# A change to a kernel

A Trainium2 kernel in raw Bass. Each change is traced through the code before it is run; then its result is given, and at the end why.

## The inputs

From the reference program:

~~~python
D_MODEL = 1024
BATCH = 1
SEQ = 2048
DEPTH = 2
DEC_BATCH = 8
DEC_SEQ = 8
PAST_LEN = 8192
PAGE_SIZE = 128
ATTN_HEADS = 8
KV_HEADS = 2
HEAD_DIM = 64
Q_PER_KV = ATTN_HEADS // KV_HEADS
ATTN_WIDTH = ATTN_HEADS * HEAD_DIM
KV_WIDTH = KV_HEADS * HEAD_DIM
WINDOW = 128
ROPE_THETA = 10000.0
HG_HEADS = 4
HG_DK = 128
HG_DV = 128
HG_KW = HG_HEADS * HG_DK
HG_VW = HG_HEADS * HG_DV
HG_CHUNK = 64
MIX_WIDTH = ATTN_WIDTH + HG_VW
IN_COLS = 2 * ATTN_WIDTH + 2 * KV_WIDTH + 2 * HG_KW + 2 * HG_VW
PLE_DIM = 256
DN_ALPHA = (2 * DEPTH) ** 0.25
DN_BETA = (8 * DEPTH) ** -0.25
NORM_EPS = 1e-5
NEG_INF = -1e30
kernel_name = 'hymba_swa_sink_hgrn2_deepnorm_decode_step'
_drawn_inputs = setup_inputs
def setup_inputs(seed: int = 0) -> dict:
    key = jax.random.key(seed)
    ks = jax.random.split(key, 20)
    cache_w = min(WINDOW, PAST_LEN)
    f32 = jnp.float32
    col_scale = jnp.concatenate([
        jnp.ones((ATTN_WIDTH + KV_WIDTH,), f32),
        jnp.full((KV_WIDTH,), DN_BETA, f32),
        jnp.ones((ATTN_WIDTH + 2 * HG_KW,), f32),
        jnp.full((HG_VW,), DN_BETA, f32),
        jnp.ones((HG_VW,), f32)])
    w_in = jax.random.normal(ks[7], (DEPTH, D_MODEL, IN_COLS), f32) * D_MODEL ** -0.5 * col_scale
    return {
        'x_prompt': jax.random.normal(ks[0], (BATCH, SEQ, D_MODEL), f32),
        'x_sample': jax.random.normal(ks[1], (DEC_BATCH, DEC_SEQ, D_MODEL), f32),
        'cache_k_win': jax.random.normal(ks[2], (DEPTH, DEC_BATCH, cache_w, KV_HEADS, HEAD_DIM), f32),
        'cache_v_win': jax.random.normal(ks[3], (DEPTH, DEC_BATCH, cache_w, KV_HEADS, HEAD_DIM), f32),
        'state_hgrn': 0.3 * jax.random.normal(ks[4], (DEPTH, DEC_BATCH, HG_HEADS, HG_DK, HG_DV), f32),
        'p_prompt': jax.random.normal(ks[5], (DEPTH, BATCH, SEQ, PLE_DIM), f32),
        'p_sample': jax.random.normal(ks[6], (DEPTH, DEC_BATCH, DEC_SEQ, PLE_DIM), f32),
        'w_in': w_in,
        'attn_sinks': 0.5 * jax.random.normal(ks[8], (DEPTH, ATTN_HEADS), f32),
        'attn_norm_g': 1.0 + 0.02 * jax.random.normal(ks[9], (DEPTH, ATTN_WIDTH), f32),
        'hg_lb_logits': 0.5 * jax.random.normal(ks[10], (DEPTH, HG_KW), f32),
        'hg_norm_g': 1.0 + 0.02 * jax.random.normal(ks[11], (DEPTH, HG_VW), f32),
        'w_out': jax.random.normal(ks[12], (DEPTH, MIX_WIDTH, D_MODEL), f32) * MIX_WIDTH ** -0.5 * DN_BETA,
        'ln_g': 1.0 + 0.02 * jax.random.normal(ks[13], (DEPTH, D_MODEL), f32),
        'ln_b': 0.02 * jax.random.normal(ks[14], (DEPTH, D_MODEL), f32),
        'w_ple_proj': jax.random.normal(ks[15], (DEPTH, PLE_DIM, D_MODEL), f32) * PLE_DIM ** -0.5,
        'w_ple_gate': jax.random.normal(ks[16], (DEPTH, D_MODEL, D_MODEL), f32) * D_MODEL ** -0.5,
    }
def setup_inputs(seed=0):
    import zlib
    import numpy as np
    out = dict(_drawn_inputs(seed))
    spreads = {}
    factors = {'attn_sinks': 8.0, 'attn_norm_g': 8.0, 'hg_norm_g': 8.0}
    for name, (base, spread) in spreads.items():
        noise = np.random.default_rng([zlib.crc32(name.encode()), seed]).standard_normal(out[name].shape)
        drawn = base * np.exp(spread * noise) if base else spread * noise
        out[name] = __import__('jax').numpy.asarray(drawn.astype(out[name].dtype))
    for name, factor in factors.items():
        out[name] = (out[name] * factor).astype(out[name].dtype)
    return out
~~~

## The kernel

This version passes the check below. Parts that the changes do not touch are left out, as marked.

~~~python
from contextlib import ExitStack
import numpy as np
import concourse.bass as bass
from concourse import mybir
F32 = mybir.dt.float32
F32R = mybir.dt.float32r
BF16 = mybir.dt.bfloat16
I32 = mybir.dt.int32
ALU = mybir.AluOpType
ACT = mybir.ActivationFunctionType
AX = mybir.AxisListType
P = 128
DEPTH = 2
D = 1024
KC = D // P
SEQ = 2048
DEC_BATCH, DEC_SEQ = 8, 8
DEC = DEC_BATCH * DEC_SEQ
NT = SEQ // P + 1
PAIRS = (NT - 1) // 2
PAST = 8192
HEADS, KV, HD = 8, 2, 64
HALF = HD // 2
AW, KVW = HEADS * HD, KV * HD
QK = AW + KVW
WIN = 128
GH, DK = 4, 128
GW = GH * DK
A_COLS = 2 * AW + 2 * KVW
R_COLS = 4 * GW
# ... lines 31 to 34 left out
NEG = -1e30
SCALE = HD ** -0.5
TINY = 2.0 ** -60
LEVELS = (64, 32, 16, 8, 4, 2, 1)
NEAR = 32
# ... lines 40 to 45 stand in the diff
    A_done act_abs act_exp act_ln blend bounds_done kc_in const_dve const_exp const_in
    den_done diag_ps ends_exp ends_prod exp_done gains_in gap_done gap_exp gap_ln gate_done gate_ps
    hT_ps h_done h_high h_low k_exp kcT_ps kcT_sb khT_ps khT_sb khx_done kx_done level_exp
    level_mm level_prod level_sub level_took ln_in logf_done lsig_done m_high m_in m_split max_done
# ... lines 50 to 56 stand in the diff
"""
class Signal:
    def __init__(self, sem, begun=0):
        self.sem, self.begun = sem, begun
    def at(self, value):
        return self.sem, value + self.begun
def following_phase(S, counts):
    return {n: Signal(signal.sem, signal.begun + counts.get(n, 0)) for n, signal in S.items()}
def wait(eng, signal, value):
    if not isinstance(value, int) or value > 0:
        eng.wait_ge(*signal.at(value))
def wait_apart(eng, passed, signal, value):
    eng.wait_ge(*signal.at(value))
# ... lines 70 to 72 left out
def token_tile(n):
    return (n - 1) % NT if isinstance(n, int) else n - 1
def semaphores(nc, ctx, names):
    return {n: Signal(ctx.enter_context(nc.semaphore(n))) for n in names.split()}
# ... lines 77 to 84 left out
ATTENTION_COUNTS = {
    **counted(NT, "x_split x_high z_kv z_q z_g rope_mul rope_sum v_copied v_moved qkT_ps qkT_sb scores_done pv_done squared"),
    **counted(NT, "ms_done rstd_done scaled gate_done tanh_done gT_ps uT_out"),
    **counted(NT - 1, "attnT_done summed ssq_ps"),
# ... lines 89 to 95 stand in the diff
    **counted(NT, "x_split x_high z_q z_f z_g z_v zqf_sb qf_ps act_abs act_exp act_ln qT_sb lsig_done kx_done bounds_done gap_done"),
    **counted(NT, "gap_exp gap_ln logf_done sum_done sig_done gate_done k_exp v_copied khx_done ends_exp ends_prod near_done"),
    **counted(NT, "A_done khT_ps khT_sb diag_ps o_done update_ps squared ms_done rstd_done normed u_done uT_ps uT_out state_done"),
    **counted(len(LEVELS) * (NT - 1) + len(DEC_LEVELS), "level_sub level_exp level_prod level_mm level_took"),
    **counted(DEC_BATCH, "rows_done sd_mm sd_done sd_read"), **counted(1, "dec_sum late_done low_read"), "zeroed": 3,
    **counted(96, "sd_in0 sd_in1"), **counted(32, "sd_in2 sd_in3"), "sd_st0": 80, "sd_st1": 64, "mix_st2": 16 * NT,
    "x_in0": 16 * (NT - 1), "x_in1": 16, "w_high": KC, "w_split": KC}
OUTPUT_COUNTS = {
    **counted(NT, "m_high m_split mix_ps p_high p_split summed stats_done var_done ve_done rstd_done scaled h_done hT_ps"),
    **counted(NT, "h_high h_low gate_ps tanh_done ple_ps blend y_done"),
    **counted(16 * NT, "m_in row_in p_in"), "ln_in": 32, "y_st0": 16 * (PAIRS + 1), "y_st1": 16 * PAIRS,
    "yT_sb": NT, "yT_st": 64 * NT,
    "hT_ps": 3, "h_turned": NT - 3, "h_moved": 256 * (NT - 3)}
class Weights:
    def __init__(self, nc, name, chunks, cols, arrived, counts, rows, gain=lambda c: None, beside=(), apart=0):
        shape = [P, chunks, cols]
        self.chunks, self.arrived, self.counts, self.rows, self.gain = chunks, arrived, counts, rows, gain
        self.apart = apart
        if apart:
            self.sections = []
            with ExitStack() as space:
                for k, size in enumerate((apart, chunks - apart)):
                    shape = [P, size, cols]
                    with nc.sbuf_tensor(f"{name}_whole{k}", shape, F32) as whole:
                        pass
                    self.sections.append((whole, *(space.enter_context(nc.sbuf_tensor(f"{name}_{n}{k}", shape, F32R))
                                                   for n in ("low", "high"))))
            return
        with nc.sbuf_tensor(name + "_whole", shape, F32) as self.whole:
            pass
        with ExitStack() as space:
            self.low = space.enter_context(nc.sbuf_tensor(name + "_low", shape, F32R))
            self.high = space.enter_context(nc.sbuf_tensor(name + "_high", shape, F32R))
            self.beside = {n: space.enter_context(nc.sbuf_tensor(name + "_" + n, shape, dt)) for n, shape, dt in beside}
# ... lines 130 to 134 left out
    def parts(self, first, last):
        (_, low, high), start = (self.sections[0], 0) if last <= self.apart else (self.sections[1], self.apart)
        return high[:, first - start:last - start, :], low[:, first - start:last - start, :]
    def load_part(self, sp, dram, layer, c, part):
        _, low, high = self.of(c)
        to = (high, low)[part]
# ... lines 141 to 147 left out
    def load(self, sp, dram, layer, first, last):
        for c in range(first, last):
            sp.dma_start(self.of(c)[0], self.rows(dram, layer, c)).then_inc(self.arrived[c], 16)
    def round(self, act, S, layer, c):
        act.wait_ge(self.arrived[c], self.counts(c, layer))
        whole, _, high = self.of(c)
        act.activation(high, whole, ACT.Copy,
                       scale=1.0 if self.gain(c) is None else self.gain(c)).then_inc(S["w_high"].sem, 1)
    def remainder(self, eng, S, c):
        whole, low, high = self.of(c)
        high = high.bitcast(F32)
        split = S["w_split"].sem
        eng.wait_ge(*S["w_high"].at(c + 1))
        if self.gain(c) is None:
            eng.tensor_tensor(low, whole, high, ALU.subtract).then_inc(split, 1)
        else:
            eng.scalar_tensor_tensor(out=low, in0=whole, scalar=self.gain(c), in1=high, op0=ALU.mult,
                                     op1=ALU.subtract).then_inc(split, 1)
# ... lines 166 to 173 left out
class RecurrenceLead:
    def __init__(self, nc, layer, dram, S, weights, raw):
        with nc.psum_tensor(f"r{layer}_Z", [P, 2048], F32) as self.Z:
            pass
        self.raw = raw
        self.layer, self.dram, self.S, self.weights = layer, dram, S, weights
        self.xh, self.xl = ([weights.beside[f"{n}{k}"] for k in range(2)] for n in ("xh", "xl"))
        self.columns = {"q": slice(0, GW), "f": slice(GW, 2 * GW), "v": slice(2 * GW, 3 * GW), "g": slice(3 * GW, 4 * GW)}
        self.banks = {"q": self.Z[:, 0:512], "f": self.Z[:, 512:1024], "g": self.Z[:, 1024:1536], "v": self.Z[:, 1536:2048]}
        self.done = {"q": S["z_q"], "f": S["z_f"], "v": S["z_v"], "g": S["z_g"]}
    def load_x(self, sp, n):
        S = self.S
        sp.dma_start(self.raw[n][:, :, :], self.dram["xT0" if self.layer == 0 else "xT1"][token_tile(n)])\
            .then_inc((S["x_in0"], S["x_in1"])[n].sem, 16)
    def split_high(self, act, n):
        S = self.S
# ... lines 190 to 196 left out
    def split_low(self, eng, n):
        S = self.S
        eng.wait_ge(*S["x_high"].at(n + 1))
        if n == 0:
            for q in range(4):
                part = eng.tensor_tensor(quarter(self.xl[0][:, :, :], q), strided(self.raw[0][:, :, :], q),
                                         quarter(self.xh[0][:, :, :].bitcast(F32), q), ALU.subtract)
        else:
            part = eng.tensor_tensor(self.xl[n][:, :, :], self.raw[n][:, :, :], self.xh[n][:, :, :].bitcast(F32), ALU.subtract)
        part.then_inc(S["x_split"].sem, 1)
    def project_high(self, pe, whats, c):
        S, w = self.S, self.weights
# ... lines 209 to 216 left out
        S, w = self.S, self.weights
# ... lines 218 to 222 left out
class OutputLead:
    def __init__(self, nc, layer, dram, S, weights, second):
        with nc.psum_tensor(f"o{layer}_MX", [P, D], F32) as self.MX, nc.psum_tensor(f"o{layer}_HT", [P, D], F32) as self.HT:
            pass
        with ExitStack() as space:
            def sb(name, shape, dt=F32):
                return space.enter_context(nc.sbuf_tensor(f"o{layer}_" + name, shape, dt))
            self.mraw = sb("mraw", [P, KC, P])
            mh, ml = (sb(f"{n}0", [P, KC, P], F32R) for n in ("mh", "ml"))
            self.hh = sb("hh", [P, KC, P], F32R)
            with nc.sbuf_tensor(f"o{layer}_hT", [P, KC, P], F32) as self.hT:
                pass
            self.hl = sb("hl", [P, KC, P], F32R)
            self.stats, self.mv, self.rstd, self.ve = sb("stats", [P, 2, 6]), sb("mv", [P, 2]), sb("rstd", [P, 1]), sb("ve", [P, 1])
            self.yT = sb("yT", [P, KC, P])
            sb("between", [P, 24])
            self.xrow, self.ln_g, self.ln_b = sb("xrow", [P, D]), sb("ln_g", [P, D]), sb("ln_b", [P, D])
            self.mh, self.ml = ([a, sb(f"{n}1", [P, KC, P], F32R)] for n, a in (("mh", mh), ("ml", ml)))
            self.hb = [sb(f"hb{k}", [P, D]) for k in range(2)]
            self.th = sb("th", [P, D])
            sb("gates", [P, 640])
            self.praw, self.ph, self.pl = sb("praw", [P, PC, P]), sb("ph", [P, PC, P], F32R), sb("pl", [P, PC, P], F32R)
        self.layer, self.dram, self.S, self.weights = layer, dram, S, weights
        raw1, high1, low1 = second
        self.raw, self.high, self.low = (self.mraw, raw1), (mh, high1), (ml, low1)
# ... lines 248 to 253 left out
    def load_norm(self, sp):
        for to, name in ((self.ln_g, "ln_g"), (self.ln_b, "ln_b")):
            sp.dma_start(to[:, :], self.dram[name][self.layer].partition_broadcast(P)).then_inc(self.S["ln_in"].sem, 16)
    def split_high(self, act, n):
        act.wait_ge(*self.S["m_in"].at(16 * n + 16))
        wait(act, self.S["mix_ps"], n - 1)
        act.activation(self.high[n % 2][:, :, :], self.raw[n % 2][:, :, :], ACT.Copy).then_inc(self.S["m_high"].sem, 1)
    def split_low(self, pool, n):
        pool.wait_ge(*self.S["m_high"].at(n + 1))
        wait(pool, self.S["mix_ps"], n - 1)
# ... lines 264 to 272 left out
    def mix(self, pe, n, c):
        S, w = self.S, self.weights
# ... lines 275 to 277 left out
        high, low = w.parts(0, KC)
        for half in (slice(0, 512), slice(512, 1024)):
            mm = split_products(pe, (self.MX, self.HT)[n][:, half], self.high[n], self.low[n], high[:, :, half],
                                low[:, :, half], (c,), c == 0, c == KC - 1)
# ... lines 282 to 292 stand in the diff
        for c in range(first, last):
            self.weights.round(act, self.S, self.layer, c)
    def remainder(self, dve, first, last):
        for c in range(first, last):
            self.weights.remainder(dve, self.S, c)
    def split_high(self, act, raw):
        act.wait_ge(*self.S["x_in0"].at(16))
        act.activation(self.xh[:, :, :], raw[:, :, :], ACT.Copy).then_inc(self.S["x_high"].sem, 1)
    def split_low(self, dve, raw):
# ... lines 302 to 308 stand in the diff
            return ctx.enter_context(nc.sbuf_tensor(f"a{layer}_" + name, shape, dt))
        def ps(name, cols):
            return ctx.enter_context(nc.psum_tensor(f"a{layer}_" + name, [P, cols], F32))
        near = weights.beside
        xraw, xh, xl = ([near[f"{n}{k}"] for k in range(2)] for n in ("xraw", "xh", "xl"))
        probs, pT, kc, vc, kcT = (near[n] for n in ("probs", "pT", "kc", "vc", "kcT"))
# ... lines 315 to 320 left out
        attnT, squared, per_row = sb("attnT", [P, 4, P]), sb("squared", [P, 4, P]), sb("per_row", [P, P])
        u = sb("u", [P, AW])
        ones = sb("ones", [P, 1])
        ssq, ms, rstd = sb("ssq", [P, 1]), sb("ms", [P, 1]), sb("rstd", [P, 1])
        gate = [sb(f"gate{k}", [P, AW]) for k in range(2)]
# ... lines 326 to 332 stand in the diff
        so = sb("so", [P, 4, HD])
        ahead, never = sb("ahead", [P, P]), sb("never", [P, P])
# ... lines 335 to 346 left out
        own, before = slice(P, 2 * P), slice(0, P)
        part, part_high, part_low = (weights.beside[n] for n in ("part", "part_high", "part_low"))
        @block.sync
        def _(sp):
            def load_part(c):
                sp.dma_start(part[:, :], parts(dram, layer, c)).then_inc(S["part_in"].sem, 16)
            def exchange_part(c):
                sp.wait_ge(*S["w_split"].at(KC + c + 1))
                for i, of in enumerate((part_high, part_low)):
                    sp.dma_start(dram["w_parts"][layer, i, c], of[:, :].bitcast(F32)).then_inc(S["part_st"].sem, 16)
                if c + 1 < PARTS:
                    load_part(c + 1)
            def load_x(j, k):
                n = 2 * j + k
                wait(sp, S["x_split"], n - 1)
                sp.dma_start(xraw[k][:, :, :], dram["xT0" if layer == 0 else "xT1"][token_tile(n)])\
                        .then_inc((S["x_in0"], S["x_in1"])[k].sem, 16)
            def store_mix(j, k):
                n = 2 * j + k
                sp.wait_ge(*S["uT_out"].at(n + 1))
                for s in range(KV):
                    for e in range(2):
                        of, to = slice(HD * s, HD * s + HD), slice(HD * e, HD * e + HD)
                        sp.dma_start(dram["mixT"][n - 1, to, 2 * s:2 * s + 2, :], mixT[k][of, e::2, :])\
                            .then_inc((S["mix_st0"], S["mix_st1"])[k].sem, 16)
# ... lines 372 to 388 stand in the diff
            sp.wait_ge(*S["rope_sum"].at(1))
            sp.wait_ge(*S["v_moved"].at(1))
            for b in range(DEC_BATCH):
                rows = slice(b * DEC_SEQ, (b + 1) * DEC_SEQ)
                sp.dma_start(vn[:, b, :], v[0][rows, :]).then_inc(S["vn_in"].sem, 16)
# ... lines 394 to 396 left out
            for c in range(4):
                for g in range(4):
                    b = 4 * (c % 2) + g
                    to = dram["regroup"][b * DEC_SEQ:(b + 1) * DEC_SEQ, (c // 2) * 256:(c // 2 + 1) * 256]
                    sp.dma_start(to.rearrange("t (h d) -> h t d", h=4), so[32 * g:32 * g + 32, c, :])\
# ... lines 402 to 407 stand in the diff
                sp.dma_start(dram["mixT"][NT - 1, :, c, :], mixT[0][:, c, :]).then_inc(S["mix_st0"].sem, 16)
            sp.dma_start(C["gains"][:, 0:KC, 0], dram["gains"][layer]).then_inc(S["gains_in"].sem, 16)
            load_part(0)
            for j in range(1, PAIRS - 1):
                load_x(j + 1, 1)
                exchange_part(3 * (j - 1))
                store_mix(j - 1, 1)
                load_x(j + 2, 0)
# ... lines 416 to 418 left out
            sp.wait_ge(*S["x_split"].at(NT))
# ... lines 420 to 424 left out
            sp.wait_ge(*lead.S["x_split"].at(1))
# ... lines 426 to 434 left out
            sp.wait_ge(*S["win_st"].at(16 * (2 + 2 * DEC_BATCH + 3)))
            sp.wait_ge(*S["mix_st0"].at(64 * (PAIRS + 1)))
            sp.wait_ge(*S["mix_st1"].at(64 * PAIRS))
            sp.wait_ge(*S["part_st"].at(32 * PARTS))
        @block.gpsimd
        def _(pool):
            def split_low(j, k):
# ... lines 442 to 444 left out
                pool.tensor_tensor(xl[k][:, :, :], xraw[k][:, :, :], xh[k][:, :, :].bitcast(F32),
                                   ALU.subtract).then_inc(S["x_split"].sem, 1)
            def rope_sum(j, k):
# ... lines 448 to 450 left out
                if isinstance(n, int) and n == 1:
                    pool.wait_ge(*S["win_st"].at(16 * (2 + 2 * DEC_BATCH)))
                pool.tensor_tensor(qk[:, :], by_cos[:, :], by_sin[:, :], ALU.add).then_inc(S["rope_sum"].sem, 1)
            def root(j, k):
                n = 2 * j + k
                wait(pool, S["scaled"], n)
                pool.wait_ge(*S["ms_done"].at(n + 1))
                pool.tensor_tensor(rstd[:, :], ms[:, :], C["neg_half"][:, 0:1], ALU.pow).then_inc(S["rstd_done"].sem, 1)
            if layer == 0:
                split_low(0, 0)
            split_low(0, 1)
            rope_sum(0, 0)
            split_low(1, 0)
            rope_sum(0, 1)
# ... lines 465 to 484 left out
        def _(act):
            def split_high(j, k):
                n = 2 * j + k
                act.wait_ge(*(S["x_in0"], S["x_in1"])[k].at(16 * j + 16))
# ... lines 489 to 494 left out
                act.activation(th[:, :], Zg, ACT.Tanh, scale=0.5).then_inc(S["tanh_done"].sem, 1)
# ... lines 496 to 545 left out
                square.then_inc(S["squared"].sem, 1)
# ... lines 547 to 591 left out
                           accum_out=ssq[:, :]).then_inc(S["squared"].sem, 1)
            copy_v(1, 0)
            act.wait_ge(*S["gT_ps"].at(1))
            act.activation(mixT[0][:, :, :], T[:, :], ACT.Copy).then_inc(S["uT_out"].sem, 1)
# ... lines 596 to 625 left out
        def _(dve):
# ... lines 627 to 631 left out
            def rope(j, k):
                n = 2 * j + k
                dve.wait_ge(*S["z_q"].at(n + 1))
                dve.wait_ge(*S["z_kv"].at(n + 1))
                wait(dve, S["rope_sum"], n)
                at = token_tile(n)
                for s in range(2):
                    dve.tensor_tensor(cosv[:, :, s, :], zhalves[:, :, s, :],
                                      cos[:, at, :].unsqueeze(1).to_broadcast([P, 10, HALF]), ALU.mult)
                dve.tensor_tensor(sinv[:, :, half[0]], zqk[:, :, half[1]],
                                  nsin[:, at, :].unsqueeze(1).to_broadcast([P, 10, HALF]), ALU.mult)
                dve.tensor_tensor(sinv[:, :, half[1]], zqk[:, :, half[0]],
                                  sin[:, at, :].unsqueeze(1).to_broadcast([P, 10, HALF]), ALU.mult)\
                    .then_inc(S["rope_mul"].sem, 1)
# ... lines 646 to 651 left out
                    .then_inc(S["sinkd_done"].sem, 1)
# ... lines 653 to 665 left out
            def gates(j, k):
                n = 2 * j + k
                dve.wait_ge(*S["tanh_done"].at(n + 1))
                dve.scalar_tensor_tensor(out=gate[k][:, :], in0=th[:, :], scalar=1.0, in1=Zg, op0=ALU.add,
                                         op1=ALU.mult).then_inc(S["gate_done"].sem, 1)
# ... lines 671 to 695 left out
            def sum_squares(j, k):
                n = 2 * j + k
                dve.wait_ge(*S["squared"].at(n + 1))
# ... lines 699 to 713 left out
            def gated(j, k):
# ... lines 715 to 718 left out
                dve.tensor_tensor(mixT[k][:, :, :].rearrange("p j t -> p (j t)"),
                                  attnT[:, :, :].rearrange("p j t -> p (j t)"), T[:, :], ALU.mult)\
                    .then_inc(S["uT_out"].sem, 1)
# ... lines 722 to 734 stand in the diff
            dve.memset(v[1][:, :], 0.0).then_inc(S["zeroed"].sem, 1)
            if layer == 0:
# ... lines 737 to 743 stand in the diff
                side = dve.scalar_tensor_tensor(out=sides[rows, i, :], in0=ahead[rows, :], scalar=0.0, in1=C["ident"][rows, :],
                                                op0=ALU.is_ge, op1=ALU.add)
            side.then_inc(S["masks_done"].sem, 1)
            dve.wait_ge(*S["masks_done"].at(1))
            for i in range(2):
                rows = slice(64 * i, 64 * i + 64)
# ... lines 750 to 757 stand in the diff
                dve.tensor_reduce(top[:, c], scores[:, c, :], AX.X, ALU.max).then_inc(S["max_done"].sem, 1)
                small_max(s + 1, c, slice(HEADS + 2 * s, HEADS + 2 * s + 2))
# ... lines 760 to 764 left out
            rope(0, 1)
# ... lines 766 to 768 left out
            gates(0, 1)
# ... lines 770 to 772 left out
            dve.wait_ge(*S["squared"].at(1))
# ... lines 774 to 779 left out
            def low_part(c):
                dve.wait_ge(*S["w_high"].at(KC + c + 1))
                dve.scalar_tensor_tensor(out=part_low[:, :], in0=part[:, :], scalar=C["gains"][:, c, :],
                                         in1=part_high[:, :].bitcast(F32), op0=ALU.mult, op1=ALU.subtract)\
                    .then_inc(S["w_split"].sem, 1)
# ... lines 785 to 822 left out
        def _(pe):
# ... lines 824 to 886 left out
            def values(j, k):
# ... lines 888 to 890 left out
                wait(pe, S["uT_out"], n)
# ... lines 892 to 902 left out
            pe.wait_ge(*S["x_split"].at(1))
            pe.wait_ge(*S["x_high"].at(1))
            for c in range(KC):
                pe.wait_ge(*S["w_split"].at(c + 1))
                for out, columns, sem in ((Z[:, 512:768], slice(AW, QK + KVW), S["z_kv"]),
# ... lines 908 to 910 left out
                                        c == KC - 1)
# ... lines 912 to 918 stand in the diff
            t.then_inc(S["kcT_ps"].sem, 1)
            transpose_qk(0, 0)
# ... lines 921 to 926 stand in the diff
                pe.matmul(scores[:, c, :], C["identb"][:, :], dec_mask[:, :], start=True, stop=False,
                          skip_group_check=True)
                for g in range(4):
                    b = 4 * bh + g
                    q = q_dec[rows, b, :, :].rearrange("p h t -> p (h t)")
                    to = scores[32 * g:32 * g + 32, c, :]
                    pe.matmul(to[:, 0:WIN], q, kcT[rows, b, :], start=False, stop=True, skip_group_check=True)
                    mm = pe.matmul(to[:, WIN:WIN + DEC_SEQ], q, kT[rows, 0, b * DEC_SEQ:(b + 1) * DEC_SEQ],
# ... lines 935 to 948 left out
            pe.wait_ge(*S["vn_in"].at(16 * (1 + DEC_BATCH)))
# ... lines 950 to 1021 left out
def recurrence_phase(nc, block, layer, C, dram, S, weights, following, first_part, lead, given, prior):
    wh, wl = weights.high, weights.low
    with ExitStack() as ctx:
        def sb(name, shape, dt=F32):
            return ctx.enter_context(nc.sbuf_tensor(f"r{layer}_" + name, shape, dt))
        def ps(name, cols):
            return ctx.enter_context(nc.psum_tensor(f"r{layer}_" + name, [P, cols], F32))
        xraw = sb("xraw", [P, KC, P])
# ... lines 1030 to 1051 left out
        O, M = ps("O", 512), ps("M", 512)
# ... lines 1053 to 1071 left out
        def _(sp):
            def load_x(n):
                wait(sp, S["x_split"], n)
                sp.dma_start(xraw[:, :, :], dram["xT0" if layer == 0 else "xT1"][token_tile(n)]).then_inc(S["x_in0"].sem, 16)
# ... lines 1076 to 1142 left out
            sp.dma_start(dram["sp"][layer].rearrange("h k v -> k h v"), state[:, :, :]).then_inc(sd_st[0].sem, 16)
# ... lines 1144 to 1153 left out
                                   ALU.subtract).then_inc(S["x_split"].sem, 1)
# ... lines 1155 to 1284 left out
                sq.then_inc(S["squared"].sem, 1)
# ... lines 1286 to 1293 left out
                copy.then_inc(S["uT_out"].sem, 1)
# ... lines 1295 to 1381 left out
                scan.then_inc(S["sum_done"].sem, 1)
# ... lines 1383 to 1454 left out
                op.then_inc(S["state_done"].sem, 1)
# ... lines 1456 to 1462 left out
                dve.tensor_tensor(u[:, :], u[:, :], gate[k][:, :], ALU.mult).then_inc(S["u_done"].sem, 1)
# ... lines 1464 to 1490 left out
            dve.sem_inc(S["state_done"].sem, 1)
# ... lines 1492 to 1508 left out
        def _(pe):
# ... lines 1510 to 1551 left out
                t.then_inc(S["uT_ps"].sem, 1)
            def level(n, l, h, sample=None):
                i, at, to = l % 2, passed(n) + l, level_bank(l)
# ... lines 1555 to 1559 left out
                for g in range(GH):
                    if h >= NEAR:
                        for r in range(0, P, NEAR):
                            block, q = r // (2 * h), slice(r // (2 * h) * h, r // (2 * h) * h + h)
# ... lines 1564 to 1733 left out
def output_phase(nc, block, layer, C, dram, S, weights, lead, first_part, prior):
    more = layer < DEPTH - 1
    with ExitStack() as ctx:
        def ps(name):
            return ctx.enter_context(nc.psum_tensor(f"o{layer}_" + name, [P, D], F32))
# ... lines 1739 to 1751 left out
        def _(sp):
# ... lines 1753 to 1761 left out
            def store_y(n, k):
                sp.wait_ge(*S["y_done"].at(n + 1))
                sp.dma_start(dram["y_all"][token_tile(n)], hb[k][:, :]).then_inc(stored[k].sem, 16)
            def store_yT(n):
# ... lines 1766 to 1768 left out
                to = dram["xT1"][token_tile(n)].rearrange("(q r) c t -> r c q t", q=4)
                for i in range(0, P, 32):
                    sp.dma_start(to[:, :, :, i:i + 32], th_blocks[i:i + 32, :, :].rearrange("r c (q t) -> r c q t", q=4))\
                        .then_inc(S["yT_st"].sem, 16)
            def move_h(n):
                wait_apart(sp, S["passed"], S["h_turned"], n - 1)
                sp.wait_ge(*S["gate_ps"].at(n))
# ... lines 1776 to 1780 left out
            def step(n, k):
# ... lines 1782 to 1785 left out
                store_y(n, k)
# ... lines 1787 to 1789 left out
            with sp.Fori(1, PAIRS) as j:
# ... lines 1791 to 1794 left out
                store_y(2 * j, 0)
                with sp.If(j < PAIRS - 1):
# ... lines 1797 to 1816 stand in the diff
                pool.wait_ge(*S["m_high"].at(n + 1))
                wait(pool, S["mix_ps"], n - 1)
                pool.tensor_tensor(ml[k][:, :, :], mraw[:, :, :], mh[k][:, :, :].bitcast(F32), ALU.subtract)\
                    .then_inc(S["m_split"].sem, 1)
            def split_p(n):
                pool.wait_ge(*S["p_high"].at(n + 1))
                wait(pool, S["ple_ps"], n)
                pool.tensor_tensor(pl[:, :, :], praw[:, :, :], ph[:, :, :].bitcast(F32), ALU.subtract)\
                    .then_inc(S["p_split"].sem, 1)
            def root(n):
                wait(pool, S["h_done"], n)
# ... lines 1828 to 1846 left out
        def _(act):
# ... lines 1848 to 1868 left out
            def gate_tanh(n):
                act.wait_ge(*S["gate_ps"].at(n + 1))
                wait(act, S["y_done"], n)
                if more:
                    wait(act, S["yT_st"], 64 * n)
                act.activation(th[:, :], GT[:, :], ACT.Tanh, scale=0.5).then_inc(S["tanh_done"].sem, 1)
# ... lines 1875 to 1894 left out
            if more:
                act.wait_ge(*S["mix_ps"].at(NT))
# ... lines 1897 to 1906 stand in the diff
                dve.wait_ge(*S["mix_ps"].at(n + 1))
                dve.wait_ge(*S["row_in"].at(16 * n + 16))
                if more:
# ... lines 1910 to 1913 left out
            def norm(n, k):
# ... lines 1915 to 1917 left out
                op.then_inc(S["stats_done"].sem, 1)
                wait_apart(dve, S["passed"], S["stats_done"], n + 1)
# ... lines 1920 to 1927 left out
                if isinstance(n, int) and n == 0:
                    dve.wait_ge(*prior["mix_st2"].at(16 * NT))
                    dve.wait_ge(*prior["sd_st0"].at(80))
                dve.scalar_tensor_tensor(out=hb[k][:, :], in0=hb[k][:, :], scalar=rstd[:, 0:1], in1=ln_b[:, :],
                                         op0=ALU.mult, op1=ALU.add).then_inc(S["h_done"].sem, 1)
# ... lines 1933 to 1984 left out
            turn_y(NT - 2, 1)
# ... lines 1986 to 1996 stand in the diff
            def product(out, high, low, parts, chunks, first=0, last=None):
                wh, wl = parts
# ... lines 1999 to 2005 left out
            def mix(n, half, k):
# ... lines 2007 to 2011 left out
                if half == 1:
                    mm.then_inc(S["mix_ps"].sem, 1)
            def turn_h(n, k):
                pe.wait_ge(*S["h_done"].at(n + 1))
# ... lines 2016 to 2027 left out
                mm.then_inc(S["gate_ps"].sem, 1)
# ... lines 2029 to 2034 left out
                mm.then_inc(S["ple_ps"].sem, 1)
# ... lines 2036 to 2043 left out
            product((MX, halves[1]), mh[0], ml[0], mixing, KC, 4, KC).then_inc(S["mix_ps"].sem, 1)
# ... lines 2045 to 2051 left out
            mm.then_inc(S["gate_ps"].sem, 1)
# ... lines 2053 to 2070 left out
class Constants:
    def __init__(self, C, dram, S, sb):
        self.C, self.dram, self.S = C, dram, S
        self.logits, self.top, self.e = sb("logits", [P, DEPTH, GH]), sb("c_top", [P, GH]), sb("c_e", [P, DEPTH, GH])
        self.total, self.inverse, self.lb = sb("total", [P, GH]), sb("inverse", [P, GH]), sb("lb", [P, GH])
        self.rest, self.first = sb("rest", [P, GH]), sb("first", [P, GH])
        self.bounds, self.none = sb("bounds", [P, DEPTH, 2, GH]), sb("none", [P, DEPTH, GH])
        self.done = 0
    def load(self, act):
        C, dram, S = self.C, self.dram, self.S
        act.dma_start(C["ident"][:, :], dram["ident"][:, :]).then_inc(S["const_in"].sem, 16)
        act.dma_start(C["sinks"][:, :, :], dram["sinks"][:, :, :]).then_inc(S["const_in"].sem, 16)
        act.dma_start(self.logits[:, :, :], dram["logits"][:, :, :]).then_inc(S["const_in"].sem, 16)
    def load_masks(self, sp):
        C, dram, S = self.C, self.dram, self.S
# ... lines 2086 to 2091 left out
                .then_inc(S["gains_in"].sem, 16)
# ... lines 2093 to 2097 left out
    def prepare(self, dve):
        C = self.C
# ... lines 2100 to 2131 left out
    def excluded(self, dve):
        dve.wait_ge(*self.S["const_exp"].at(2))
        for i in range(DEPTH):
            to = self.C["log_bounds"][:, i, 0, :]
            self.op(dve, dve.tensor_tensor(to, to, self.none[:, i, :], ALU.add))
def program(nc, dram):
    with ExitStack() as ctx:
        def sb(name, shape, dt=F32):
            return ctx.enter_context(nc.sbuf_tensor(name, shape, dt))
        S = semaphores(nc, ctx, SEMAPHORES)
        C = dict(
# ... lines 2143 to 2147 left out
        given = Constants(C, dram, S, sb)
        dram = {**dram, "w_parts": nc.dram_tensor("dram_w_parts", (DEPTH, 2, PARTS, P, D), F32, kind="Internal").ap()}
        arrived = [ctx.enter_context(nc.semaphore(f"w_arrived{c}")) for c in range(2 * KC + PC)]
        def count(phase):
            return lambda c, layer: (layer * 64 + (16, 32, 64)[phase - 1]) if c < KC else (layer * 32 + 32)
        def output_rows(dram, layer, c):
# ... lines 2154 to 2160 left out
        caches = [(n, [P, DEC_BATCH, KVW], F32) for n in ("kc", "vc", "kcT")]
        attention = Weights(nc, "w_attn", KC, A_COLS, arrived, count(1),
                            lambda dram, layer, c: dram["w_in"][layer, c, :, 0:A_COLS],
                            beside=x_parts + x_whole + caches + p_tiles + part_tiles)
        recurrence = Weights(nc, "w_rec", KC, R_COLS, arrived, count(2),
                             lambda dram, layer, c: dram["w_in"][layer, c, :, A_COLS:A_COLS + R_COLS], beside=x_parts)
        with ExitStack() as space:
            space.enter_context(nc.sbuf_tensor("w_rec_and_xh", [P, 2 * KC * R_COLS + 2 * KC * P], F32))
            raw = [space.enter_context(nc.sbuf_tensor(f"w_rec_raw{k}", [P, KC, P], F32)) for k in range(2)]
        output = Weights(nc, "w_out", 2 * KC + PC, D, arrived, count(3), output_rows,
                         apart=KC)
# ... lines 2172 to 2178 stand in the diff
                prior, S_out = S_out, following_phase(S_rec, RECURRENCE_COUNTS)
# ... lines 2180 to 2187 stand in the diff
def shape_constants():
    r = np.arange(P)
    exponent = np.float32(-np.log(10000.0)) * np.arange(HALF, dtype=np.float32) * np.float32(2.0) / np.float32(HD)
# ... lines 2191 to 2194 left out
    cos, sin = np.cos(angle.astype(np.float64)).astype(np.float32), np.sin(angle.astype(np.float64)).astype(np.float32)
# ... lines 2196 to 2210 left out
def layout(x_prompt, x_sample, cache_k_win, cache_v_win, state_hgrn, p_prompt, p_sample, w_in, attn_sinks,
           attn_norm_g, hg_lb_logits, hg_norm_g, w_out, ln_g, ln_b, w_ple_proj, w_ple_gate):
    def tiles(prompt, sample):
        lead, cols = prompt.shape[:-2], prompt.shape[-1]
# ... lines 2215 to 2227 left out
    return dict(
        xT0=transposed(x_rows), x_rows=x_rows, pT=transposed(p_rows),
        cache_k=cache_k_win.reshape(DEPTH, DEC_BATCH, WIN, KVW), cache_v=cache_v_win.reshape(DEPTH, DEC_BATCH, WIN, KVW),
# ... lines 2231 to 2259 left out
~~~

## The check

Each version is built for the chip and then run in the instruction-level simulator with its race detector on. The run must end, and the outputs must be finite and agree with the reference within bounds. A version can fail by a data race, a semaphore race, a deadlock, NaN or inf, wrong values, a read of memory that it has not written, or a refusal by the build. The simulator fills memory that was never written with NaN and refuses most reads of bytes that still belong to an earlier tile.

## Change 1, to the kernel above

~~~diff
--- before.py
+++ after.py
@@ -40,6 +40,7 @@
 NEAR_LEVELS = (16, 8, 4, 2, 1)
 DEC_LEVELS = (4, 2, 1)
 UPDATES = 3
+TABLES_AT = 7272
 PARTS = 2 * KC + PC
 SEMAPHORES = """
     dec_sum passed low_read masks_done part_in part_st
@@ -50,7 +51,7 @@
     late_done mix_ps mix_st0 mix_st1 ms_done nmax_done normed o_done pT_act pT_dve pT_ps p_high p_in
     p_split ple_ps pnT_sb pv_done qT_sb qf_ps qkT_ps qkT_sb rden_done regrouped rope_mul rope_sum row_in
     rows_done rstd_done scaled scores_done sd_done sd_in0 sd_in1 sd_in2 sd_in3 sd_mm sd_read sd_st0 sd_st1 sig_done
-    sink_done sinkd_done squared state_done stats_done sum_done tables_in tanh_done uT_out uT_ps u_done
+    sink_done sinkd_done squared state_done stats_done sum_done tables_in rotation_in tanh_done uT_out uT_ps u_done
     update_ps v_copied var_done ve_done vn_in w_high   w_split win_st x_high x_in0 x_in1
     h_turned h_moved x_split yT_sb yT_st y_done y_st0 y_st1 z_f z_g z_kv z_q z_v zeroed zqf_sb
     near_done mix_st2 folded divided unfolded attnT_done summed ssq_ps gT_ps v_moved
@@ -89,7 +90,7 @@
     **counted(KV * NT, "max_done nmax_done sinkd_done exp_done den_done rden_done pT_ps"),
     **counted(KV * (NT - 1), "folded divided unfolded"),
     **counted(1, "normed pT_act pT_dve pnT_sb kcT_ps kcT_sb zeroed sink_done"),
-    "w_high": KC + PARTS, "w_split": KC + PARTS, "part_in": 16 * PARTS, "part_st": 32 * PARTS, "gains_in": 16, "masks_done": 2, "tables_in": 6 * 16, "kc_in": 16, "vn_in": 16 * (1 + DEC_BATCH),
+    "w_high": KC + PARTS, "w_split": KC + PARTS, "part_in": 16 * PARTS, "part_st": 32 * PARTS, "gains_in": 16, "masks_done": 2, "tables_in": 3 * 16, "rotation_in": 3 * 16, "kc_in": 16, "vn_in": 16 * (1 + DEC_BATCH),
     "win_st": 16 * (2 + 2 * DEC_BATCH + 3), "regrouped": 16 * 17, "mix_st0": 64 * (PAIRS + 1), "mix_st1": 64 * PAIRS,
     "x_in0": 16 * (PAIRS + 1), "x_in1": 16 * PAIRS}
 RECURRENCE_COUNTS = {
@@ -282,11 +283,26 @@
         if c == KC - 1:
             mm.then_inc(S["mix_ps"].sem, 1)
 class AttentionLead:
-    def __init__(self, layer, dram, S, weights):
+    def __init__(self, nc, layer, dram, S, weights):
+        with nc.sbuf_tensor(f"a{layer}_ahead_of_tables", [P, TABLES_AT], F32):
+            with ExitStack() as space:
+                self.tables = [space.enter_context(nc.sbuf_tensor(f"a{layer}_table_{n}", [P, NT, HALF], F32))
+                               for n in ("cos", "sin", "nsin")]
         self.layer, self.dram, self.S, self.weights = layer, dram, S, weights
         self.xh, self.xl = weights.beside["xh0"], weights.beside["xl0"]
     def load(self, sp, first, last):
         self.weights.load(sp, self.dram, self.layer, first, last)
+    def load_tables(self, sp):
+        for to, n in zip(self.tables, ("cos", "sin", "nsin")):
+            sp.dma_start(to[:, :, :], self.dram[n][:, :, :]).then_inc(self.S["rotation_in"].sem, 16)
+    def load_caches(self, sp):
+        for n, name, signal in (("kc", "cache_k", "kc_in"), ("vc", "cache_v", "vn_in")):
+            sp.dma_start(self.weights.beside[n][:, :, :], self.dram[name][self.layer].rearrange("b w d -> w b d"))\
+                .then_inc(self.S[signal].sem, 16)
+    def load_early(self, sp):
+        for n, k in ((1, 1), (2, 0)):
+            sp.dma_start(self.weights.beside[f"xraw{k}"][:, :, :], self.dram["xT1"][token_tile(n)])\
+                .then_inc((self.S["x_in0"], self.S["x_in1"])[k].sem, 16)
     def load_x(self, sp, raw):
         sp.dma_start(raw[:, :, :], self.dram["xT1"][token_tile(0)]).then_inc(self.S["x_in0"].sem, 16)
     def round(self, act, first, last):
@@ -302,7 +318,7 @@
         dve.wait_ge(*self.S["x_high"].at(1))
         dve.tensor_tensor(self.xl[:, :, :], raw[:, :, :], self.xh[:, :, :].bitcast(F32), ALU.subtract)\
             .then_inc(self.S["x_split"].sem, 1)
-def attention_phase(nc, block, layer, C, dram, S, weights, following, lead, given, prior, parts):
+def attention_phase(nc, block, layer, C, dram, S, weights, following, lead, given, prior, parts, tables):
     wh, wl = weights.high, weights.low
     with ExitStack() as ctx:
         def sb(name, shape, dt=F32):
@@ -326,7 +342,8 @@
         mixT = [sb(f"mixT{k}", [P, 4, P]) for k in range(2)]
         behind, sides = sb("behind", [P, P]), sb("sides", [P, 2, P])
         by_cos, by_sin = sb("by_cos", [P, QK]), sb("by_sin", [P, QK])
-        cos, sin, nsin = (sb(name, [P, NT, HALF]) for name in ("cos", "sin", "nsin"))
+        here = [sb(name, [P, NT, HALF]) for name in ("cos", "sin", "nsin")]
+        cos, sin, nsin = tables or here
         vz, th, attn = sb("vz", [P, KVW]), sb("th", [P, AW]), sb("attn", [P, AW])
         vn = sb("vn", [DEC_SEQ, DEC_BATCH, KVW])
         pnT = sb("pnT", [DEC_SEQ, 4, P])
@@ -372,17 +389,17 @@
             if layer == 0:
                 load_x(0, 0)
                 weights.load(sp, dram, 0, 0, KC)
-            sp.dma_start(kc[:, :, :], dram["cache_k"][layer].rearrange("b w d -> w b d")).then_inc(S["kc_in"].sem, 16)
-            for to, table in ((cos, dram["cos"]), (sin, dram["sin"]), (nsin, dram["nsin"])):
-                sp.dma_start(to[:, :, :], table[:, :, :]).then_inc(S["tables_in"].sem, 16)
+                sp.dma_start(kc[:, :, :], dram["cache_k"][layer].rearrange("b w d -> w b d")).then_inc(S["kc_in"].sem, 16)
+                for to, table in ((cos, dram["cos"]), (sin, dram["sin"]), (nsin, dram["nsin"])):
+                    sp.dma_start(to[:, :, :], table[:, :, :]).then_inc(S["rotation_in"].sem, 16)
             for to, table in ((behind, dram["masks"][:, 1, 0:P]), (ahead, dram["masks"][:, 2, 0:P]),
                               (dec_rows, dram["masks"][:, 3, :])):
                 sp.dma_start(to[:, :], table).then_inc(S["tables_in"].sem, 16)
-            load_x(0, 1)
-            load_x(1, 0)
             if layer == 0:
+                load_x(0, 1)
+                load_x(1, 0)
                 given.load_masks(sp)
-            sp.dma_start(vc[:, :, :], dram["cache_v"][layer].rearrange("b w d -> w b d")).then_inc(S["vn_in"].sem, 16)
+                sp.dma_start(vc[:, :, :], dram["cache_v"][layer].rearrange("b w d -> w b d")).then_inc(S["vn_in"].sem, 16)
             for old, new in ((dram["cache_k"], dram["ks"]), (dram["cache_v"], dram["vs"])):
                 sp.dma_start(new[layer, :, 0:WIN - DEC_SEQ, :], old[layer, :, DEC_SEQ:WIN, :]).then_inc(S["win_st"].sem, 16)
             load_x(1, 1)
@@ -402,6 +419,8 @@
                         .then_inc(S["regrouped"].sem, 16)
             sp.wait_ge(*S["regrouped"].at(256))
             sp.dma_start(attn[0:DEC, :], dram["regroup"][:, :]).then_inc(S["regrouped"].sem, 16)
+            if layer > 0:
+                sp.wait_ge(*prior["yT_st"].at(64 * NT))
             load_x(2, 0)
             sp.wait_ge(*S["uT_out"].at(1))
             for c in range(4):
@@ -722,13 +741,8 @@
             if layer == 0:
                 given.prepare(dve)
                 dve.memset(C["gains"][:, KC:, :], 1.0)
-            else:
-                dve.wait_ge(*prior["y_st0"].at(16 * (PAIRS + 1)))
-                dve.wait_ge(*prior["y_st1"].at(16 * PAIRS))
-                dve.wait_ge(*prior["yT_st"].at(64 * NT))
             dve.tensor_scalar(nsink[:, :], C["sinks"][:, layer, :], -1.0, None, ALU.mult).then_inc(S["sink_done"].sem, 1)
             dve.wait_ge(*S["sink_done"].at(1))
-            dve.memset(never[:, :], NEG)
             dve.memset(ones[:, :], 1.0)
             dve.memset(kT[:, 1, :], 0.0)
             dve.memset(attn[:, :], 0.0)
@@ -737,7 +751,14 @@
                 for c in range(KC):
                     weights.remainder(dve, S, c)
                 given.limits(dve)
-            dve.wait_ge(*S["tables_in"].at(96))
+            dve.wait_ge(*S["rotation_in"].at(48))
+            rope(0, 0)
+            gates(0, 0)
+            if layer > 0:
+                dve.wait_ge(*prior["y_st0"].at(16 * (PAIRS + 1)))
+                dve.wait_ge(*prior["y_st1"].at(16 * PAIRS))
+            dve.memset(never[:, :], NEG)
+            dve.wait_ge(*S["tables_in"].at(48))
             dve.tensor_copy(dec_mask[:, :], dec_rows[:, :])
             for i in range(2):
                 rows = slice(64 * i, 64 * i + 64)
@@ -750,8 +771,6 @@
                 side = dve.tensor_scalar(sides[rows, 1 - i, :], sides[rows, i, :], -1.0, 1.0, ALU.mult, ALU.add)
             side.then_inc(S["masks_done"].sem, 1)
             dve.wait_ge(*S["masks_done"].at(2))
-            rope(0, 0)
-            gates(0, 0)
             dve.wait_ge(*S["scores_done"].at(1))
             for s in range(2):
                 c = slice(2 * s, 2 * s + 2)
@@ -912,7 +931,6 @@
                     if c == KC - 1:
                         mm.then_inc(sem.sem, 1)
             pe.wait_ge(*S["zeroed"].at(1))
-            pe.wait_ge(*S["masks_done"].at(1))
             pe.wait_ge(*S["kc_in"].at(16))
             for b in range(DEC_BATCH):
                 t = pe.transpose(SC[:, 1024 + b * P:1024 + (b + 1) * P], kc[:, b, :], C["ident"][:, :])
@@ -921,6 +939,7 @@
             z_kv(0, 1)
             pe.wait_ge(*S["qkT_sb"].at(1))
             pe.wait_ge(*S["kcT_sb"].at(1))
+            pe.wait_ge(*S["masks_done"].at(1))
             for c in range(4):
                 kv, bh = c // 2, c % 2
                 rows = slice(HD * kv, HD * kv + HD)
@@ -1797,20 +1816,23 @@
                     load_m(2 * j + 3)
                 store_yT(2 * j)
             if more:
-                sp.wait_ge(*S["mix_ps"].at(NT))
-                lead.load(sp, 0, 4)
-            store_y(NT - 2, 1)
-            if more:
-                lead.load(sp, 4, KC)
                 sp.wait_ge(*S["m_split"].at(NT))
                 lead.load_x(sp, mraw)
+                sp.wait_ge(*S["mix_ps"].at(NT))
+                lead.load(sp, 0, KC)
+                sp.wait_ge(*S["h_done"].at(NT))
+                lead.load_tables(sp)
+            store_y(NT - 2, 1)
             store_yT(NT - 2)
+            if more:
+                sp.wait_ge(*S["gate_ps"].at(NT))
+                lead.load_caches(sp)
+                sp.wait_ge(*S["ple_ps"].at(NT))
+                lead.load_early(sp)
             store_y(NT - 1, 0)
             store_yT(NT - 1)
             sp.wait_ge(*S["y_st0"].at(16 * (PAIRS + 1)))
             sp.wait_ge(*S["y_st1"].at(16 * PAIRS))
-            if more:
-                sp.wait_ge(*S["yT_st"].at(64 * NT))
         @block.gpsimd
         def _(pool):
             def split_m(n, k):
@@ -1897,10 +1919,8 @@
                 lead.round(act, 0, 4)
                 act.wait_ge(*S["gate_ps"].at(NT))
                 lead.split_high(act, mraw)
-                lead.round(act, 4, 5)
+                lead.round(act, 4, KC)
             gate_tanh(NT - 1)
-            if more:
-                lead.round(act, 5, KC)
         @block.vector
         def _(dve):
             def add_row(n, k, mixed=MX):
@@ -1986,11 +2006,9 @@
             if more:
                 lead.remainder(dve, 0, 4)
                 lead.split_low(dve, mraw)
-                lead.remainder(dve, 4, 5)
+                lead.remainder(dve, 4, KC)
             embed(NT - 1, 0)
             turn_y(NT - 1, 0)
-            if more:
-                lead.remainder(dve, 5, KC)
         @block.tensor
         def _(pe):
             mixing, gating, embedding = (weights.parts(*chunks) for chunks in ((0, KC), (KC, 2 * KC), (2 * KC, 2 * KC + PC)))
@@ -2172,7 +2190,7 @@
         second = (raw[1], recurrence.beside["xh1"], recurrence.beside["xl1"])
         sb("weights_space", [P, 2 * (2 * KC + PC) * D])
         S = following_phase(S, {"gains_in": 12 * 16})
-        S_out = S
+        S_out, tables = S, None
         with nc.Block() as block:
             for layer in range(DEPTH):
                 S_rec = following_phase(S, ATTENTION_COUNTS)
@@ -2180,8 +2198,9 @@
                 S_next = following_phase(S_out, OUTPUT_COUNTS)
                 lead_rec = RecurrenceLead(nc, layer, dram, S_rec, recurrence, [raw[1], raw[1]])
                 lead_out = OutputLead(nc, layer, dram, S_out, output, second)
-                lead_attn = AttentionLead(layer + 1, dram, S_next, attention)
-                attention_phase(nc, block, layer, C, dram, S, attention, recurrence, lead_rec, given, prior, output_rows)
+                lead_attn = AttentionLead(nc, layer + 1, dram, S_next, attention)
+                attention_phase(nc, block, layer, C, dram, S, attention, recurrence, lead_rec, given, prior, output_rows, tables)
+                tables = lead_attn.tables
                 recurrence_phase(nc, block, layer, C, dram, S_rec, recurrence, output, lead_rec, lead_out, given, S)
                 output_phase(nc, block, layer, C, dram, S_out, output, lead_attn, lead_out, S_rec)
                 S = S_next
~~~

### Trace

**Step 1. Hunks in order.**
- `TABLES_AT = 7272`, a word offset. New semaphore `rotation_in`. `tables_in` falls from 96 to 48, and `rotation_in` is 48.
- `AttentionLead` gains `nc`, three table tensors at base + 7272 words, and `load_tables`, `load_caches`, `load_early`.
- `attention_phase` takes `tables`. Layer 1 uses them instead of `here`.
- Attention SP: layer 1 no longer loads `kc`, the tables, x tiles 1 and 2, or `vc`. A `yT_st` wait is added before `load_x(2, 0)`.
- Attention DVE: waits on `y_st0`, `y_st1` and `yT_st` leave the start. The first two return before `memset(never)`. `rope(0,0)` and `gates(0,0)` move before the masks.
- Attention PE: `masks_done` 1 is waited for later.
- Output SP tail: x, weights, tables, caches and early x, each behind a wait. The final `yT_st` wait is gone.
- Output ACT and DVE tails: chunks 4 to 7 are rounded and split in one go.
- `program`: passes `nc` and `tables`.

**Step 2. Do the new counts agree?** In layer 0, three `rotation_in` increments of 16 give 48 and three mask loads give `tables_in` 48. In layer 1, `load_tables` gives 48 on `S_next`. `kc_in` gets 16 once. `vn_in` gets 16 plus 8 × 16 = 144, the PE's wait. The totals agree.

**Step 3. What lies under the tables in the output phase?** Taking the printed sizes in words: `mraw`, `mh`, `ml`, `hh`, `hl` end at 5120. The four small tensors take 16 to 40 by padding, then come `yT` 1024, `between` 24 and `xrow` 1024. `ln_g` therefore starts near 7208 to 7232 and `ln_b` ends near 9256 to 9280. The tables are 3 × 17 × 32 = 1632 words, 7272 to 8904, inside `ln_g` and `ln_b`. The last norm's final instruction reads `ln_b` and increments `h_done`, and `load_tables` follows `sp.wait_ge(*S["h_done"].at(NT))`. That wait covers the overwrite. Whether 7272 is also the attention phase's own offset depends on lines left out; `between` and `gates` do not settle it.

**Step 4. What lies under the caches and early tiles?** Attention weights: low 0–10240, high 10240–20480. If `x_parts` is four tiles of 1024, it reaches 24576, `xraw0` and `xraw1` reach 26624, `kc` 27648 and `vc` 28672. Output section 0 is 0–16384. Section 1 low is 16384–26624 (embedding chunks from 24576), and high is 26624–36864 (gating first). So `kc` and `vc` overwrite gating high, behind `gate_ps` NT, and `xraw` overwrites embedding low, behind `ple_ps` NT. Both waits name the right reader.

**Step 5. Do the rounded weights overwrite live ones?** Chunk 3's high part ends at 10240 + 4 × 1280 = 15360. Chunk 4 runs to 16640 and enters gating low. ACT waits for `gate_ps` NT between `lead.round(act, 0, 4)` and the rest. `whole` ends at 10240, loaded after `mix_ps` NT. No live bytes are hit.

**Step 6. Can the longer SP waits close a cycle?** SP waits for `h_done` 17 before `store_y(15, 1)`. Norm 16 uses `hb[0]`, whose earlier store, tile 14, is issued in the loop at j = 7. ACT's `gate_tanh(16)` needs `yT_st` 1024, hence `store_yT(15)`, and stands behind weights already requested. SP's `gate_ps` and `ple_ps` waits come after `store_yT(15)`. No cycle appears in the printed lines.

**Step 7. Is xT1 written before it is read?** `load_early` reads the tiles of n = 1 and n = 2. `gate_tanh(n)` waits for `yT_st` 64·n, so ACT passed 192 long before the last gate products. The tail `load_x` reads n = 0 and stands behind `m_split` 17, later than the early gates. The other layer 1 load before the moved wait is n = 3, also old. DRAM order holds.

**Step 8. Which bytes lost their store waits?** `hb[0]` lies near 11304–12352. Continuing from 8904: `vz`, `th`, `attn`, `vn`, `pnT` reach 11592, `so` 11848, `ahead` 11976, `never` 12104. `never` is written after `y_st0` and `y_st1`. `ahead` is loaded by SP after its own waits on both. `rope(0,0)` and `gates(0,0)` write `by_cos`, `by_sin` and `gate[0]`, all declared before the tables. Output `th`, source of `store_yT`, starts near 13350; the tensors of attention lines 335 to 346 are left out, so that overlap stays unresolved.

**Step 9. Do the x semaphores keep one DMA in flight each?** Tail `load_x` does `.then_inc(self.S["x_in0"].sem, 16)` for n = 0. `load_early`, with (2, 0), adds 16 to the same `x_in0`. ACT's `split_high` waits for `x_in0` 16 and reads `mraw`. Formerly n = 2 went through `load_x(1, 0)`, whose `wait(sp, S["x_split"], n - 1)` is `x_split` ≥ 1. That requires `x_high` 1, hence ACT's passed wait on 16. The removed block took this wait along.

**Step 10. Does another wait replace it?** Before `load_early`, SP waits for `m_split`, `mix_ps`, `h_done`, `gate_ps` and `ple_ps` at NT, plus those in `store_y(15)` and `store_yT(15)`. `gate_ps` NT precedes ACT's wait on `x_in0` (`act.wait_ge(*S["gate_ps"].at(NT))`, then `lead.split_high`), so it proves nothing about it. `turn_y(NT - 2, 1)` and the last norm stand before DVE's lead work. `ple_ps` NT comes from the PE, whose lines are partly left out; no printed line ties it to the x split. SP never waits for `x_in0` itself.

**Step 11. What does that allow?** Start: 0. The n = 0 DMA may have delivered 15 of its engine increments while n = 2 starts. One increment from n = 2 makes 16. The Trainium skill's DMA page states this: two DMAs in flight on one semaphore let a wait pass before the first has landed, and issue order is not completion order. `xraw1` uses `x_in1`, which has a single DMA in flight and no such problem.

**Step 12. The masks.** The PE waits for `masks_done` 1 before reading `dec_mask`. The cache transposes read `kc` and `ident`, neither of which needs it.

**Step 13. Weighing.** The bytes under the early loads are guarded by the right readers. The `x_in0` increment for n = 2 is not ordered after the wait for 16. Left-out PE waits and the table offset remain the uncertainty. The forecast is a semaphore race on `x_in0` at the end of layer 0's output phase.

Verdict before the run: it fails with a semaphore race (chance of passing: 29 in 100).

### Result

The version failed with a semaphore race.

~~~text
SemaphoreRace: Pool (I-11228) increments semaphore 215:x_split from 35 to 36 and is not ordered after PE (I-12443)'s wait for it >= 35, which can be met by DVE (I-10172) (incremented it to 35) and also by this update: on hardware the wait may pass after either.
~~~

## Trying a fix

Layer 1's `x_split` begins at 34, after 17 counts each from attention and recurrence. DVE makes 35 in `AttentionLead.split_low` for n = 0; Pool makes 36 in `split_low(0, 1)`, following the x tile in `xraw[1]`. PE's wait for 35 is `pe.wait_ge(*S["x_split"].at(1))`. The tile's load formerly followed the stores of y. `store_y(NT - 1, 0)` needs `y_done` from `embed(NT - 1, 0)`, after DVE's split. `lead.load_early(sp)` now precedes that store, so Pool's increment is ordered after neither DVE's nor PE's wait. Step 9 found the lost `x_split` wait only for n = 2 on `x_in0`. The repair puts both loads behind the first split. One wait ahead of the loop in `load_early` covers both tiles and keeps them early.

~~~diff
--- before.py
+++ after.py
@@ -301,4 +301,5 @@
                 .then_inc(self.S[signal].sem, 16)
     def load_early(self, sp):
+        sp.wait_ge(*self.S["x_split"].at(1))
         for n, k in ((1, 1), (2, 0)):
             sp.dma_start(self.weights.beside[f"xraw{k}"][:, :, :], self.dram["xT1"][token_tile(n)])\
~~~

Pool's increment will follow `x_in1`, SP's new wait and thus DVE's increment to 35. The same wait implies ACT's passed wait on `x_in0`, closing steps 9 to 11. No count changes. SP waits after `store_yT(NT - 2)`, with all weights and `mraw` already requested, so no printed line closes a cycle. The dropped store waits over tensors in left-out lines and the offset 7272 could still hide a second fault, but the weight is towards passing. Chance of passing: 77 in 100.

The patched version passed the check.

The run confirms that the added wait cures the race, in the simulator, since the patched version was not run on a chip. SP now holds both early loads until DVE's split. The last stores of y are not held further, since `store_y(NT - 1, 0)` needs `embed(NT - 1, 0)`, which DVE runs after that split. A wait for `x_split` 1 on Pool's side of the n = 1 split would order this increment too and would leave the loads free. The run does not show that `x_in0` needed closing. No second fault appeared.

## Why change 1 failed

The rule, settled from the tools' source: an increment that a wait for at least a count did not count is safe after the wait, or after the increments that it counted. Before the change SP issued the n = 1 load after `store_y(NT - 1, 0)`, and that store's `y_done` wait already kept the order; the tail's `yT_st` wait, behind `turn_y(NT - 1, 0)`, kept it as well. The code decides harm: `w_split` 1 precedes DVE's split, so an early pass could let PE read `xl[0]` unwritten and a chip compute wrong values, unless a wait in the left-out lines 892 to 902 holds PE (not run).

The trace in hindsight. The outcome was reached by a wrong cause: steps 9 to 11 chose `x_in0`, the message names `x_split`. The forecast in step 13 is wrong in its last sentence, which names `x_in0` as the semaphore that the check would report. Whether the n = 2 increment of `x_in0` was also unordered rests on left-out lines ahead of `ple_ps`, as step 10 half conceded; one message about `x_split` neither shows nor clears that. Step 11 also set the n = 1 load aside after checking only `x_in1`, though that load releases Pool's increment. No step asked what the old place of the n = 1 load, behind the last stores of y, had ordered on `x_split`; step 10 even counted the waits in `store_y(15)` and `store_yT(15)`, but not the lost one in `store_y(NT - 1, 0)`. The pass of the patched version settles, for the simulator, the doubts on the offset 7272 and on output `th`. The recounted offsets and counts hold.

To carry over. When a load is moved ahead of a wait, list every semaphore that the load's consumers increment, besides the load's own. For each wait that does not count such an increment, check that the increment is still ordered after the wait, or after the increments that the wait counted; here that was `x_split`.
